# A change to a kernel

A Trainium2 kernel in Tile. Each change is traced through the code before it is run; then its result is given, and at the end why.

## The inputs

From the reference program:

~~~python
D_MODEL = 1024
BATCH = 1
SEQ = 512
DEPTH = 2
A_PATTERNS = ((128, 1), (512, 4), (2048, 16))
A_GROUPS = 3
A_HEADS = 8
A_HEAD_DIM = 64
A_WIDTH = A_HEADS * A_HEAD_DIM
A_BLOCK = 128
M_HEADS = 16
M_Q_LORA = 256
M_KV_LORA = 128
M_NOPE = 64
M_ROPE = 32
M_V = 64
M_WIDTH = M_HEADS * M_V
ROPE_THETA = 10000.0
Q_BLOCK = 128
REL_BUCKETS = 32
REL_MAX_DIST = 2048
N_BIAS_HEADS = A_GROUPS * A_HEADS
EPS = 1e-6
NEG_INF = -1e30
SPLIT_SIZES = (3 * A_GROUPS * A_WIDTH, A_WIDTH, M_Q_LORA, M_KV_LORA, M_ROPE, M_WIDTH, 2 * D_MODEL)
D_IN = sum(SPLIT_SIZES)
SPLIT_IDX = tuple(sum(SPLIT_SIZES[:i + 1]) for i in range(len(SPLIT_SIZES) - 1))
kernel_name = 'hybrid_dilated_mla_gated_block'
_drawn_inputs = setup_inputs
def setup_inputs(seed: int = 0) -> dict:
    key = jax.random.key(seed)
    ks = jax.random.split(key, 16)
    n = jax.random.normal
    f32 = jnp.float32
    x = n(ks[0], (BATCH, SEQ, D_MODEL), f32)
    c = n(ks[1], (BATCH, D_MODEL), f32)
    positions = jnp.broadcast_to(jnp.arange(SEQ, dtype=jnp.int32)[None], (BATCH, SEQ))
    w_ada = n(ks[2], (DEPTH, D_MODEL, 3 * D_MODEL), f32) * (0.5 * D_MODEL ** -0.5)
    b_ada = n(ks[3], (DEPTH, 3 * D_MODEL), f32) * 0.01
    norm_g = 1.0 + 0.01 * n(ks[4], (DEPTH, D_MODEL), f32)
    w_in = n(ks[5], (DEPTH, D_MODEL, D_IN), f32) * D_MODEL ** -0.5
    q_norm_g = 1.0 + 0.01 * n(ks[6], (DEPTH, M_Q_LORA), f32)
    w_uq = n(ks[7], (DEPTH, M_Q_LORA, M_HEADS * (M_NOPE + M_ROPE)), f32) * M_Q_LORA ** -0.5
    kv_norm_g = 1.0 + 0.01 * n(ks[8], (DEPTH, M_KV_LORA), f32)
    w_ukv = n(ks[9], (DEPTH, M_KV_LORA, M_HEADS * (M_NOPE + M_V)), f32) * M_KV_LORA ** -0.5
    w_out_a = n(ks[10], (DEPTH, A_WIDTH, D_MODEL), f32) * A_WIDTH ** -0.5
    w_out_b = n(ks[11], (DEPTH, M_WIDTH, D_MODEL), f32) * M_WIDTH ** -0.5
    w_o = n(ks[12], (DEPTH, D_MODEL, D_MODEL), f32) * D_MODEL ** -0.5
    rel_bias = n(ks[13], (REL_BUCKETS, N_BIAS_HEADS), f32) * 0.5
    final_norm_g = 1.0 + 0.01 * n(ks[14], (D_MODEL,), f32)
    return {'x': x, 'c': c, 'positions': positions, 'w_ada': w_ada, 'b_ada': b_ada, 'norm_g': norm_g,
            'w_in': w_in, 'q_norm_g': q_norm_g, 'w_uq': w_uq, 'kv_norm_g': kv_norm_g, 'w_ukv': w_ukv,
            'w_out_a': w_out_a, 'w_out_b': w_out_b, 'w_o': w_o, 'rel_bias': rel_bias, 'final_norm_g': final_norm_g}
def setup_inputs(seed=0):
    import zlib
    import numpy as np
    out = dict(_drawn_inputs(seed))
    spreads = {}
    factors = {'b_ada': 8.0,
     'norm_g': 8.0,
     'q_norm_g': 8.0,
     'w_uq': 2.794,
     'kv_norm_g': 8.0,
     'rel_bias': 4.104,
     'final_norm_g': 5.751}
    for name, (base, spread) in spreads.items():
        noise = np.random.default_rng([zlib.crc32(name.encode()), seed]).standard_normal(out[name].shape)
        drawn = base * np.exp(spread * noise) if base else spread * noise
        out[name] = __import__('jax').numpy.asarray(drawn.astype(out[name].dtype))
    for name, factor in factors.items():
        out[name] = (out[name] * factor).astype(out[name].dtype)
    return out
~~~

## The kernel

This version passes the check below.

~~~python
import math
from contextlib import ExitStack
import numpy as np
import concourse.bass as bass
import concourse.tile as tile
from concourse import mybir
from concourse._compat import with_exitstack
F32 = mybir.dt.float32
F32R = mybir.dt.float32r
I32 = mybir.dt.int32
AF = mybir.ActivationFunctionType
ALU = mybir.AluOpType
D = 1024
S = 512
DEPTH = 2
NT = 4
KC = 8
REL_BUCKETS = 32
REL_MAX_DIST = 2048
EPS = 1e-6
NEG = -1e30
MAGIC = 12582912.0
SA = 0.125
COL_Q, COL_K, COL_V = 0, 1536, 3072
COL_AZ = 4608
COL_CQ = 5120
COL_CKV = 5376
COL_KR = 5504
COL_MZ = 5536
COL_GATE = 6560
UW = 384
BW = UW + 512
INV_FREQ = [float.fromhex(t) for t in (
    '0x1.0000000000000p+0', '0x1.1feb340000000p-1', '0x1.43d1360000000p-2', '0x1.6c310e0000000p-3',
    '0x1.99999a0000000p-4', '0x1.ccab840000000p-5', '0x1.030dc60000000p-5', '0x1.235a720000000p-6',
    '0x1.47ae140000000p-7', '0x1.7089380000000p-8', '0x1.9e7c700000000p-9', '0x1.d22a500000000p-10',
    '0x1.0624de0000000p-10', '0x1.26d42c0000000p-11', '0x1.4b96c00000000p-12', '0x1.74eea60000000p-13')]
C_EYE, C_MASK, C_SEL, C_FREQ, C_SGN, C_W = 0, 128, 640, 768, 769, 770
def _t5_bucket(dist):
    exact = REL_BUCKETS // 2
    d = np.maximum(dist, 1).astype(np.float32)
    large = exact + (np.log(d / np.float32(exact)) / np.float32(math.log(REL_MAX_DIST / exact))
                     * np.float32(REL_BUCKETS - exact)).astype(np.int32)
    return np.where(dist < exact, dist, np.minimum(large, REL_BUCKETS - 1))
def _split12(v, n):
    out = []
    for _ in range(n - 1):
        m, e = math.frexp(v)
        p = math.ldexp(math.floor(m * 4096.0), e - 12)
        out.append(p)
        v -= p
    out.append(float(np.float32(v)))
    return out
def _consts():
    c = np.zeros((128, C_W), np.float32)
    c[:, C_EYE:C_EYE + 128] = np.eye(128, dtype=np.float32)
    tok = np.arange(128)
    c[:, C_MASK + 384:C_MASK + 512] = np.where(tok[None, :] <= tok[:, None], 0.0, NEG)
    r = np.arange(64)
    m = np.arange(128)
    c[:64, C_SEL:C_SEL + 128] = (r[:, None] % 32 == m[None, :] % 32)
    c[:64, C_FREQ] = np.array(INV_FREQ, np.float32)[r % 16]
    c[:64, C_SGN] = np.where((r >= 32) & (r < 48), -1.0, 1.0)
    oh = np.zeros((REL_BUCKETS, BW), np.float32)
    bm = np.zeros((24, BW), np.float32)
    for e in range(UW):
        j = 255 - e
        if 0 <= j <= 128:
            oh[_t5_bucket(np.array(j)), e] = 1.0
        else:
            bm[:, e] = NEG
    for g in (1, 2):
        for e in range(256):
            delta = 127 - e
            x = UW + 256 * (g - 1) + e
            if delta >= 0 and (g == 1 or delta % 4 == 0):
                oh[_t5_bucket(np.array(4 * delta)), x] = 1.0
            else:
                bm[:, x] = NEG
    return c, oh, bm
def f32(ap):
    return ap.bitcast(F32)
@with_exitstack
def trunk(ctx, tc, x, c, positions, w_ada, b_ada, norm_g, w_in, q_norm_g, w_uq, kv_norm_g, w_ukv,
          w_out_a, w_out_b, w_o, rel_bias, final_norm_g, cst, ohb, bmask, out):
    nc = tc.nc
    V, A, G, T = nc.vector, nc.scalar, nc.gpsimd, nc.tensor
    dma = nc.sync.dma_start
    cp = ctx.enter_context(tc.tile_pool(name="cp", bufs=1))
    sb = ctx.enter_context(tc.tile_pool(name="sb", bufs=1))
    dp = ctx.enter_context(tc.tile_pool(name="dp", bufs=1, space=bass.MemoryType.DRAM))
    ps = ctx.enter_context(tc.tile_pool(name="ps", bufs=1, space=bass.MemoryType.PSUM))
    BUFS = dict(hTh=8, hTl=8, stage=3, wh=3, wl=3, qh=4, ql=4, kh=4, kl=4, v=12, lat=6, p=8, ph=4, pl=4,
                pth=3, ptl=3, zs=2, yy=2, bias=3, acc=2, ahl=1)
    cnt = [0]
    def nm(s):
        cnt[0] += 1
        return f"{s}_{cnt[0]}"
    def t2(tag, dt=F32, shape=(128, 512)):
        return sb.tile(list(shape), dt, tag=tag, name=nm(tag), bufs=BUFS[tag])
    def small(shape, tag, bufs=2, dt=F32):
        return sb.tile(list(shape), dt, tag=tag, name=nm(tag), bufs=bufs)
    def bank(tag, dt=F32):
        return ps.tile([128, 512], dt, tag=tag, name=nm(tag), bufs=dict(pj=2, s=3, t=2, o=1)[tag])
    def mm(o, l, r, start, stop):
        T.matmul(o, l, r, start=start, stop=stop, skip_group_check=True)
    cs = cp.tile([128, C_W], F32, name="cs")
    dma(cs, cst)
    eye = cs[:, C_EYE:C_EYE + 128]
    mask = cs[:, C_MASK:C_MASK + 512]
    eye_r = cp.tile([128, 128], F32R, name="eye_r")
    V.tensor_copy(eye_r, eye)
    sel_r = cp.tile([64, 128], F32R, name="sel_r")
    V.tensor_copy(sel_r, cs[:64, C_SEL:C_SEL + 128])
    one_f = t2("acc", F32, (128, 128))
    V.memset(one_f, 1.0)
    one_r = cp.tile([128, 128], F32R, name="one_r")
    V.tensor_copy(one_r, one_f)
    one2 = one_r[:, 0:2]
    def col8(src, n):
        t = cp.tile([128, n], F32, name=nm("col"))
        dma(t, src.rearrange("(k p) -> p k", p=128))
        return t
    c_raw = col8(c[0], KC)
    cact = cp.tile([128, KC], F32, name="cact")
    A.activation(cact, c_raw, AF.Tanh, scale=0.5)
    V.tensor_scalar(cact, cact, 1.0, 0.5, ALU.add, ALU.mult)
    V.tensor_tensor(cact, cact, c_raw, ALU.mult)
    chl = cp.tile([128, KC, 2], F32R, name="chl")
    A.activation(chl[:, :, 0], cact, AF.Copy)
    V.tensor_tensor(chl[:, :, 1], cact, f32(chl[:, :, 0]), ALU.subtract)
    def split(dst_h, dst_l, src, lo=None):
        A.activation(dst_h, src, AF.Copy)
        (lo or G).tensor_tensor(dst_l, src, f32(dst_h), ALU.subtract)
    def load_w(src, nk, cols):
        st = sb.tile([128, 1024], F32, tag="stage", name=nm("stage"), bufs=BUFS["stage"])
        st = st[:, :nk * cols].rearrange("p (k c) -> p k c", k=nk)
        dma(st, src.rearrange("(k p) c -> p k c", p=128))
        return st
    def wpair(nk, cols):
        return tuple(sb.tile([128, 1024], F32R, tag=t, name=nm(t), bufs=BUFS[t])[:, :nk * cols]
                     .rearrange("p (k c) -> p k c", k=nk) for t in ("wh", "wl"))
    def wload(src, nk, cols):
        st = load_w(src, nk, cols)
        w = wpair(nk, cols)
        split(*w, st)
        return w
    def proj(o, w, rhs, nk, first=True):
        wh, wl = w
        for k in range(nk):
            xh, xl = rhs[k]
            mm(o, wh[:, k, :], xh, first and k == 0, False)
            mm(o, wl[:, k, :], xh, False, False)
            mm(o, wh[:, k, :], xl, False, k == nk - 1)
    def ada_cols(l, c0, dst, bcol, on_pe=False):
        st = load_w(w_ada[l][:, c0:c0 + 128], KC, 128)
        pj = bank("pj")
        if on_pe:
            wh, wl = wpair(KC, 128)
            split(wh, wl, st)
            for k in range(KC):
                mm(pj[:, 0:2], wh[:, k, :], chl[:, k, :], k == 0, False)
                mm(pj[:, 0:2], wl[:, k, :], chl[:, k, :], False, k == KC - 1)
            t = small([128, 2], "adt")
            V.tensor_copy(t, pj[:, 0:2])
            V.scalar_tensor_tensor(dst, t[:, 0:1], t[:, 1:2], bcol, ALU.add, ALU.add)
            return
        acc = t2("acc", F32, (128, 128))
        V.tensor_scalar(acc, st[:, 0, :], cact[:, 0:1], None, ALU.mult)
        for k in range(1, KC):
            V.scalar_tensor_tensor(acc, st[:, k, :], cact[:, k:k + 1], acc, ALU.mult, ALU.add)
        hl = t2("ahl", F32R, (128, 256))
        split(hl[:, :128], hl[:, 128:], acc)
        mm(pj[:, 0:2], hl[:, :128], one2, True, False)
        mm(pj[:, 0:2], hl[:, 128:], one2, False, True)
        V.tensor_tensor(dst, pj[:, 0:1], bcol, ALU.add)
    def rsqrt(v, n):
        vh = small([128, n], "rs_vh")
        V.tensor_scalar(vh, v, -0.5, None, ALU.mult)
        iy = small([128, n], "rs_i", dt=I32)
        V.tensor_scalar(iy, v.bitcast(I32), 1, None, ALU.arith_shift_right)
        y = small([128, n], "rs_y")
        V.tensor_scalar(y.bitcast(I32), iy, -1.0, float(0x5f3759df), ALU.mult, ALU.add)
        t = small([128, n], "rs_t")
        for _ in range(4):
            V.tensor_tensor(t, y, y, ALU.mult)
            V.tensor_tensor(t, t, vh, ALU.mult)
            V.scalar_tensor_tensor(y, t, 1.5, y, ALU.add, ALU.mult)
        return y
    def mean_sq_bc(tiles_groups, denoms):
        st = bank("pj")
        first = True
        ng = len(tiles_groups)
        for g, tiles in enumerate(tiles_groups):
            for i, xt in enumerate(tiles):
                sq = t2("p")
                V.tensor_tensor(sq, xt, xt, ALU.mult)
                sh, sl = t2("ph", F32R), t2("pl", F32R)
                split(sh, sl, sq)
                for t in range(NT):
                    o = st[:, 2 * (g * NT + t):2 * (g * NT + t) + 2]
                    mm(o, sh[:, 128 * t:128 * t + 128], one2, first, False)
                    mm(o, sl[:, 128 * t:128 * t + 128], one2, False, i == len(tiles) - 1)
                    first = False
        n = NT * ng
        v = small([128, n], "ms")
        for g in range(ng):
            V.tensor_scalar(v[:, g * NT:(g + 1) * NT],
                            st[:, 2 * g * NT:2 * (g + 1) * NT].rearrange("p (n t) -> p n t", t=2)[:, :, 0],
                            1.0 / denoms[g], EPS, ALU.mult, ALU.add)
        r = rsqrt(v, n)
        res = []
        for g in range(ng):
            bc = bank("pj")
            dh, dl = t2("ph", F32R), t2("pl", F32R)
            for t in range(NT):
                sl_ = slice(128 * t, 128 * t + 128)
                rc = r[:, g * NT + t:g * NT + t + 1]
                A.activation(dh[:, sl_], eye, AF.Copy, scale=rc)
                V.scalar_tensor_tensor(dl[:, sl_], eye, rc, f32(dh[:, sl_]), ALU.mult, ALU.subtract)
                mm(bc[:, sl_], one_r, dh[:, sl_], t == 0, False)
                mm(bc[:, sl_], one_r, dl[:, sl_], False, True)
            res.append(bc)
        return res
    def make_h(xT, Ac, Bc):
        bc, = mean_sq_bc([xT], [D])
        res = []
        for k in range(KC):
            u = t2("p")
            V.tensor_tensor(u, xT[k], bc, ALU.mult)
            hh, hl = t2("hTh", F32R), t2("hTl", F32R)
            A.activation(hh, u, AF.Identity, scale=Ac[:, k:k + 1], bias=Bc[:, k:k + 1])
            V.tensor_scalar(u, u, Ac[:, k:k + 1], Bc[:, k:k + 1], ALU.mult, ALU.add)
            G.tensor_tensor(hl, u, f32(hh), ALU.subtract)
            res.append((hh, hl))
        return res
    def ada_AB(l, first=False):
        ng = col8(norm_g[l], KC)
        bs = col8(b_ada[l][0:2 * D], 2 * KC)
        Ac = cp.tile([128, KC], F32, name=nm("Ac"))
        Bc = cp.tile([128, KC], F32, name=nm("Bc"))
        for i in range(KC):
            ada_cols(l, D + 128 * i, Ac[:, i:i + 1], bs[:, KC + i:KC + i + 1])
            V.scalar_tensor_tensor(Ac[:, i:i + 1], Ac[:, i:i + 1], 1.0, ng[:, i:i + 1], ALU.add, ALU.mult)
            ada_cols(l, 128 * i, Bc[:, i:i + 1], bs[:, i:i + 1], on_pe=first)
        return Ac, Bc
    def ada_gate(l):
        Gc = cp.tile([128, KC], F32, name=nm("Gc"))
        bs = col8(b_ada[l][2 * D:], KC)
        for i in range(KC):
            ada_cols(l, 2 * D + 128 * i, Gc[:, i:i + 1], bs[:, i:i + 1])
        V.tensor_scalar(Gc, Gc, 0.25, None, ALU.mult)
        return Gc
    XTAGS = ["qh", "ql", "kh", "kl"] * 2
    xT = [t2(t) for t in XTAGS]
    for t in range(NT):
        xs = sb.tile([128, 1024], F32, tag="stage", name=nm("stage"), bufs=BUFS["stage"])
        dma(xs, x[0, 128 * t:128 * t + 128, :])
        xh, xl = (a[:, 0, :] for a in wpair(1, D))
        split(xh, xl, xs)
        for k4 in range(2):
            pj = bank("pj")
            for i in range(4):
                k = 4 * k4 + i
                mm(pj[:, 128 * i:128 * i + 128], xh[:, 128 * k:128 * k + 128], eye_r, i == 0, False)
                mm(pj[:, 128 * i:128 * i + 128], xl[:, 128 * k:128 * k + 128], eye_r, False, True)
            for i in range(4):
                e = V.tensor_copy if i % 2 else A.copy
                e(xT[4 * k4 + i][:, 128 * t:128 * t + 128], pj[:, 128 * i:128 * i + 128])
    AB0 = ada_AB(0, True)
    bvec = dp.tile([24, BW], F32, name="bvec")
    btile = dp.tile([8, 128, 512], F32, name="btile")
    def build_bias():
        oh = sb.tile([128, 1024], F32, tag="stage", name=nm("stage"), bufs=BUFS["stage"])[:REL_BUCKETS, :BW]
        bm = sb.tile([128, 1024], F32, tag="stage", name=nm("stage"), bufs=BUFS["stage"])[:24, :BW]
        dma(oh, ohb)
        dma(bm, bmask)
        rb = cp.tile([REL_BUCKETS, 24], F32, name="rb")
        dma(rb, rel_bias)
        V.tensor_scalar(rb, rb, 1.0 / SA, None, ALU.mult)
        for c0 in range(0, BW, 512):
            n = min(512, BW - c0)
            pj = bank("pj")
            mm(pj[:24, :n], rb, oh[:, c0:c0 + n], True, True)
            V.tensor_tensor(bm[:, c0:c0 + n], bm[:, c0:c0 + n], pj[:24, :n], ALU.add)
        dma(bvec, bm)
        bv = bvec[:, :]
        for pq in range(4):
            src = bass.AP(tensor=bv.tensor, offset=bv.offset + 127 - pq, ap=[[BW, 8], [-4, 32], [1, 256]])
            dma(btile[:, 32 * pq:32 * pq + 32, 0:256], src)
        for g in (1, 2):
            src = bass.AP(tensor=bv.tensor, offset=bv.offset + 8 * g * BW + UW + 256 * (g - 1) + 127,
                          ap=[[BW, 8], [-1, 128], [1, 128]])
            dma(btile[:, :, 128 + 128 * g:256 + 128 * g], src)
    build_bias()
    TQe = cp.tile([128, 512], F32, name="TQe")
    TQo = cp.tile([128, 512], F32, name="TQo")
    def build_rope():
        pi_ = t2("yy", I32)
        dma(pi_[:64, :], positions[0:1, :].to_broadcast([64, S]))
        pos = t2("zs")[:64, :]
        V.tensor_copy(pos, pi_[:64, :])
        fr = cs[:64, C_FREQ:C_FREQ + 1]
        r = t2("yy")[:64, :]
        G.tensor_scalar(r, pos, fr, None, ALU.mult)
        e = t2("zs")[:64, :]
        k = t2("p")[:64, :]
        u = t2("p")[:64, :]
        big = _split12(2.0 * math.pi * 2048.0, 4)
        two = _split12(2.0 * math.pi, 4)
        G.memset(e, 0.0)
        for period, parts in ((2.0 * math.pi * 2048.0, big), (2.0 * math.pi, two)):
            G.tensor_scalar(k, r, 1.0 / period, None, ALU.mult)
            G.tensor_scalar(k, k, MAGIC, None, ALU.add)
            G.tensor_scalar(k, k, -MAGIC, None, ALU.add)
            for i, pt in enumerate(parts):
                G.tensor_scalar(u, k, -pt, None, ALU.mult)
                dst = r if i < 2 else e
                G.tensor_tensor(dst, dst, u, ALU.add)
        G.tensor_tensor(r, r, e, ALU.add)
        ab = t2("p")[:64, :]
        A.activation(ab[:32, :], r[:32, :], AF.Abs)
        V.tensor_scalar(ab[:32, :], ab[:32, :], -1.0, math.pi / 2, ALU.mult, ALU.add)
        lim = 3.1415925
        V.tensor_scalar(ab[32:64, :], r[32:64, :], lim, -lim, ALU.min, ALU.max)
        A.activation(TQo[:64, :], ab, AF.Sin, scale=cs[:64, C_SGN:C_SGN + 1])
        G.memset(TQo[64:128, :], 1.0)
        G.memset(TQe[0:64, :], 1.0)
        V.tensor_copy(TQe[64:128, :], TQo[0:64, :])
    build_rope()
    xd = dp.tile([KC, 128, 512], F32, name="xd")
    yd = dp.tile([12, 128, 512], F32, name="yd")
    def perm(ap, p):
        return ap.rearrange("d (t q a) -> d q t a", t=4, q=4)[:, p]
    def phase(ap, p):
        return ap.rearrange("d (i q) -> d q i", q=4)[:, p]
    def layer(l, xT, Ac, Bc, hooks):
        w = w_in[l]
        for k in range(KC):
            dma(xd[k], xT[k])
        hT = make_h(xT, Ac, Bc)
        xT.clear()
        def proj_tiles(col, cols, use):
            for i in range(cols // 128):
                wt = wload(w[:, col + 128 * i:col + 128 * i + 128], KC, 128)
                pj = bank("pj")
                proj(pj, wt, hT, KC)
                use(i, pj)
        def zgate(col):
            out_ = []
            def use(i, pj):
                z = t2("zs")
                A.activation(z, pj, AF.Tanh, scale=0.5)
                V.scalar_tensor_tensor(z, z, 1.0, pj, ALU.add, ALU.mult)
                out_.append(z)
            proj_tiles(col, 256, use)
            return out_
        def a_qk(j):
            res = []
            for g in range(3):
                pair = []
                for nm_, base in (("q", COL_Q), ("k", COL_K)):
                    col = base + 512 * g + 128 * j
                    wt = wload(w[:, col:col + 128], KC, 128)
                    pj = bank("pj")
                    proj(pj, wt, hT, KC)
                    h, lo = t2(nm_ + "h", F32R), t2(nm_ + "l", F32R)
                    src, dh, dl = pj, h, lo
                    if g > 0:
                        src = pj.rearrange("d (i q) -> d q i", q=4)
                        dh, dl = (a.rearrange("d (q i) -> d q i", q=4) for a in (h, lo))
                    elif nm_ == "q":
                        src = pj.rearrange("d (t a q) -> d t q a", t=4, q=4)
                        dh, dl = (a.rearrange("d (t q a) -> d t q a", t=4, q=4) for a in (h, lo))
                    A.activation(dh, src, AF.Copy)
                    V.tensor_tensor(dl, src, f32(dh), ALU.subtract)
                    pair.append((h, lo))
                res.append(pair)
            return res
        def v_evac(pj, n):
            v = t2("v", F32R)
            src = pj[:, :64 * n].rearrange("p (i e c) -> p i e c", e=2, c=64)
            b = v[:, :128 * n]
            hi = bass.AP(tensor=b.tensor, offset=b.offset, ap=[list(b.ap[0]), [256, n // 2], [192, 2], [1, 64]])
            lo0 = b[:, 64:128 * n]
            lo = bass.AP(tensor=b.tensor, offset=lo0.offset, ap=[list(b.ap[0]), [256, n // 2], [64, 2], [1, 64]])
            A.activation(hi, src, AF.Copy)
            V.tensor_tensor(lo, src, f32(hi), ALU.subtract)
            return v
        def a_v(half):
            res = []
            for g in range(3):
                col = COL_V + 512 * g + 256 * half
                ws = [wload(w[512 * i:512 * i + 512, col:col + 256], 4, 256) for i in range(2)]
                vt = []
                for t in range(NT):
                    pj = bank("pj")
                    o = pj[:, :256]
                    for k in range(KC):
                        xh, xl = hT[k]
                        wh, wl = ws[k // 4]
                        if g == 0:
                            ah, al = xh[:, 128 * t:128 * t + 128], xl[:, 128 * t:128 * t + 128]
                        else:
                            ah, al = phase(xh, t), phase(xl, t)
                        mm(o, ah, wh[:, k % 4, :], k == 0, False)
                        mm(o, al, wh[:, k % 4, :], False, False)
                        mm(o, ah, wl[:, k % 4, :], False, k == KC - 1)
                    vt.append(v_evac(pj, 4))
                res.append(vt)
            return res
        G0_BLOCKS = ((1, 0, 0, 256), (2, 0, 256, 256), (3, 1, 0, 256), (0, 1, 256, 128))
        def a_scores(j, e, qk, stat):
            r0 = slice(64 * e, 64 * e + 64)
            bt = t2("bias")
            dma(bt, btile[2 * j + e])
            m0, l0, m12, l12 = stat
            pieces = []
            def scores(o, g, qsl, ksl):
                (qh, ql), (kh, kl) = qk[g]
                mm(o, qsl(qh)[r0], ksl(kh)[r0], True, False)
                mm(o, qsl(qh)[r0], ksl(kl)[r0], False, False)
                mm(o, qsl(ql)[r0], ksl(kh)[r0], False, True)
            x0 = small([128, 4], "x0")
            x12 = small([128, 2, 4], "x12")
            nm0, nm12 = m0[:, e, :], m12[:, :, e, :]
            sp = [bank("s"), bank("s")]
            pp = [t2("p"), t2("p")]
            for qb, pc, c0, n in G0_BLOCKS:
                o = sp[pc][:, c0:c0 + n]
                k0 = 128 * (qb - 1) if n == 256 else 0
                scores(o, 0, lambda a: a[:, 128 * qb:128 * qb + 128], lambda a: a[:, k0:k0 + n])
                V.tensor_tensor_reduce(pp[pc][:, c0:c0 + n], o, bt[:, 256 - n:256], 1.0, -3e38,
                                       ALU.add, ALU.max, x0[:, qb:qb + 1])
            V.tensor_scalar(nm0, x0, -SA, None, ALU.mult)
            for qb, pc, c0, n in G0_BLOCKS:
                A.activation(pp[pc][:, c0:c0 + n], pp[pc][:, c0:c0 + n], AF.Exp, bias=nm0[:, qb:qb + 1],
                             scale=SA, accum_out=l0[:, e, qb:qb + 1])
            for g in (1, 2):
                o = bank("s")
                pt = t2("p")
                pp.append(pt)
                for p in range(4):
                    sl = slice(128 * p, 128 * p + 128)
                    scores(o[:, sl], g, lambda a: a[:, sl], lambda a: a[:, sl])
                    V.tensor_tensor_reduce(pt[:, sl], o[:, sl], bt[:, 128 + 128 * g:256 + 128 * g], 1.0, -3e38,
                                           ALU.add, ALU.max, x12[:, g - 1, p:p + 1])
                V.tensor_scalar(nm12[:, g - 1, :], x12[:, g - 1, :], -SA, None, ALU.mult)
                for p in range(4):
                    sl = slice(128 * p, 128 * p + 128)
                    A.activation(pt[:, sl], pt[:, sl], AF.Exp, bias=nm12[:, g - 1, p:p + 1],
                                 scale=SA, accum_out=l12[:, g - 1, e, p:p + 1])
            return pp
        def swap_blocks(dst, src, ns):
            for qb in range(4):
                for p in range(4):
                    G.tensor_copy(dst[32 * p:32 * p + 32, 0:ns, qb], src[32 * qb:32 * qb + 32, 0:ns, p])
        def a_factors(stat, e):
            m0_, l0_, m12_, l12_ = stat
            m0, l0 = m0_[:, e, :], l0_[:, e, :]
            m1, m2, l1, l2 = m12_[:, 0, e, :], m12_[:, 1, e, :], l12_[:, 0, e, :], l12_[:, 1, e, :]
            ml = small([128, 2, 4], "ml")
            V.tensor_tensor(ml[:, 0, :], m1, m2, ALU.min)
            ed = small([128, 2, 4], "ed")
            V.tensor_tensor(ed[:, 0, :], ml[:, 0, :], m1, ALU.subtract)
            V.tensor_tensor(ed[:, 1, :], ml[:, 0, :], m2, ALU.subtract)
            A.activation(ed, ed, AF.Exp)
            tl = small([128, 2, 4], "tl")
            V.tensor_tensor(tl, l12_[:, :, e, :], ed, ALU.mult)
            V.tensor_tensor(ml[:, 1, :], tl[:, 0, :], tl[:, 1, :], ALU.add)
            mn = small([128, 2, 4], "mn")
            swap_blocks(mn, ml, 2)
            M = small([128, 4], "M")
            V.tensor_tensor(M, m0, mn[:, 0, :], ALU.min)
            en = small([128, 2, 4], "en")
            V.tensor_tensor(en[:, 0, :], M, m0, ALU.subtract)
            V.tensor_tensor(en[:, 1, :], M, mn[:, 0, :], ALU.subtract)
            A.activation(en, en, AF.Exp)
            L = small([128, 2, 4], "L")
            V.tensor_tensor(L[:, 0, :], l0, en[:, 0, :], ALU.mult)
            V.tensor_tensor(L[:, 1, :], mn[:, 1, :], en[:, 1, :], ALU.mult)
            V.tensor_tensor(L[:, 0, :], L[:, 0, :], L[:, 1, :], ALU.add)
            V.reciprocal(L[:, 0, :], L[:, 0, :])
            f0 = small([128, 4], "f0")
            V.tensor_tensor(f0, en[:, 0, :], L[:, 0, :], ALU.mult)
            fn = small([128, 1, 4], "fn")
            V.tensor_tensor(fn[:, 0, :], en[:, 1, :], L[:, 0, :], ALU.mult)
            fp = small([128, 1, 4], "fp")
            swap_blocks(fp, fn, 1)
            f12 = small([128, 2, 4], "f12")
            V.tensor_tensor(f12[:, 0, :], ed[:, 0, :], fp[:, 0, :], ALU.mult)
            V.tensor_tensor(f12[:, 1, :], ed[:, 1, :], fp[:, 0, :], ALU.mult)
            return f0, f12
        evac_flip = [0]
        def evac(dst, src):
            evac_flip[0] ^= 1
            if evac_flip[0]:
                A.activation(dst, f32(src), AF.Copy)
            else:
                V.tensor_copy(dst, f32(src))
        def scaled_split(p, blocks):
            h, lo = t2("ph", F32R), t2("pl", F32R)
            for c0, n, f in blocks:
                sl = slice(c0, c0 + n)
                A.activation(h[:, sl], p[:, sl], AF.Copy, scale=f)
                V.scalar_tensor_tensor(lo[:, sl], p[:, sl], f, f32(h[:, sl]), ALU.mult, ALU.subtract)
            return h, lo
        def transposed(srcs):
            res = []
            n = 128 * len(srcs)
            for i, tag in enumerate(("pth", "ptl")):
                tp = bank("t", F32R)
                for b, s in enumerate(srcs):
                    T.transpose(tp[:, 128 * b:128 * b + 128], s[i], eye_r)
                pt = t2(tag, F32R)
                evac(pt[:, :n], tp[:, :n])
                res.append(pt)
            return res
        def cols(hl, c0):
            return tuple(a[:, c0:c0 + 128] for a in hl)
        def a_pv(e, pp, f0, f12, vt, hh):
            o = bank("o")
            vs = slice(128 * hh, 128 * hh + 128)
            def pv(osl, vtile, ptiles, c0, n, first, last):
                mm(osl, vtile[:, vs], ptiles[0][:, c0:c0 + n], first, False)
                mm(osl, vtile[:, vs], ptiles[1][:, c0:c0 + n], False, last)
            h0 = [scaled_split(pp[pc], [(c0, n, f0[:, qb:qb + 1]) for qb, pc_, c0, n in G0_BLOCKS if pc_ == pc])
                  for pc in range(2)]
            own = {0: cols(h0[1], 256), 1: cols(h0[0], 128), 2: cols(h0[0], 384), 3: cols(h0[1], 128)}
            prev = {1: cols(h0[0], 0), 2: cols(h0[0], 256), 3: cols(h0[1], 0)}
            pa = transposed([own[0], prev[1], own[1], prev[2]])
            pv(o[:, 0:256], vt[0][0], pa, 0, 256, True, False)
            pv(o[:, 128:384], vt[0][1], pa, 256, 256, False, False)
            pb = transposed([own[2], prev[3], own[3]])
            pv(o[:, 256:512], vt[0][2], pb, 0, 256, False, False)
            pv(o[:, 384:512], vt[0][3], pb, 256, 128, False, False)
            for g in (1, 2):
                hl = scaled_split(pp[1 + g], [(128 * p, 128, f12[:, g - 1, p:p + 1]) for p in range(4)])
                pt = transposed([cols(hl, 128 * p) for p in range(4)])
                for p in range(4):
                    pv(perm(o, p), vt[g][p], pt, 128 * p, 128, False, g == 2 and p == 3)
            return o
        def o_evac(y, e, o, reorder=False):
            d, r = (slice(0, 64), slice(64, 128)) if e == 0 else (slice(64, 128), slice(0, 64))
            yo, oa, ob = y[d, :], o[d, :], o[r, :]
            if reorder:
                yo = yo.rearrange("d (t a q) -> d t q a", t=4, q=4)
                oa, ob = (a.rearrange("d (t q a) -> d t q a", t=4, q=4) for a in (oa, ob))
            A.activation(yo, ob, AF.Copy)
            V.tensor_tensor(yo, oa, yo, ALU.add)
        def a_attn(j, qk, vt, z):
            stat = (small([128, 2, 4], "m0"), small([128, 2, 4], "l0"),
                    small([128, 2, 2, 4], "m12"), small([128, 2, 2, 4], "l12"))
            y = t2("yy")
            for e in range(2):
                pp = a_scores(j, e, qk, stat)
                f0, f12 = a_factors(stat, e)
                o = a_pv(e, pp, f0, f12, vt, 2 * (j % 2) + e)
                o_evac(y, e, o, True)
            G.tensor_tensor(y, y, z, ALU.mult)
            dma(yd[j], y)
        qk = a_qk(0)
        vt = a_v(0)
        z = zgate(COL_AZ)
        for j in range(4):
            a_attn(j, qk, vt, z[j % 2])
            if j < 3:
                qk = a_qk(j + 1)
            if j == 1:
                vt = a_v(1)
                z = zgate(COL_AZ + 256)
            hooks(f"a{j}")
        lat = []
        def lat_use(i, pj):
            t = t2("p")
            V.tensor_copy(t, pj)
            lat.append(t)
        proj_tiles(COL_CQ, 256, lat_use)
        proj_tiles(COL_CKV, 128, lat_use)
        gq = small([128, 2], "gq")
        dma(gq, q_norm_g[l].rearrange("(k p) -> p k", p=128))
        gkv = small([128, 1], "gkv")
        dma(gkv, kv_norm_g[l].rearrange("(k p) -> p k", p=128))
        bcs = mean_sq_bc([lat[0:2], lat[2:3]], [256, 128])
        latr = []
        for i in range(3):
            u = lat[i]
            V.scalar_tensor_tensor(u, u, gq[:, i:i + 1] if i < 2 else gkv, bcs[0 if i < 2 else 1], ALU.mult, ALU.mult)
            h, lo = t2("lat", F32R), t2("lat", F32R)
            split(h, lo, u)
            latr.append((h, lo))
        cqT, ckvT = latr[:2], latr[2:]
        st = load_w(w[:, COL_KR:COL_KR + 32], KC, 32)
        kwh, kwl = wpair(KC, 64)
        for d0, s0, n in ((0, 0, 32), (32, 16, 16), (48, 0, 16)):
            split(kwh[:, :, d0:d0 + n], kwl[:, :, d0:d0 + n], st[:, :, s0:s0 + n])
        pj = bank("pj")
        proj(pj[:64, :], (kwh, kwl), hT, KC)
        tk = t2("p")
        V.tensor_tensor(tk[:64, :], pj[:64, :], TQo[:64, :], ALU.mult)
        th, tl = t2("ph", F32R), t2("pl", F32R)
        split(th[:64, :], tl[:64, :], tk[:64, :])
        pj = bank("pj")
        mm(pj, sel_r, th[:64, :], True, False)
        mm(pj, sel_r, tl[:64, :], False, True)
        K = [(t2("kh", F32R), t2("kl", F32R)) for _ in range(4)]
        for e in range(4):
            d = slice(64, 128) if e % 2 == 0 else slice(0, 64)
            A.activation(K[e][0][d, :], pj[d, :], AF.Copy)
            V.tensor_tensor(K[e][1][d, :], pj[d, :], f32(K[e][0][d, :]), ALU.subtract)
        def m_weights(q):
            st = load_w(w_uq[l][:, 384 * q:384 * q + 384], 2, 384)
            uh, ul = (a[:, 0, :] for a in wpair(1, 1024))
            for k in range(2):
                sv = st[:, k, :].rearrange("p (i e c) -> p i e c", e=2, c=96)
                def put(off, pstep, s0, n):
                    dst = []
                    for ut in (uh, ul):
                        b = ut[:, 512 * k + off:]
                        dst.append(bass.AP(tensor=b.tensor, offset=b.offset, ap=[list(b.ap[0]), [256, 2], [pstep, 2], [1, n]]))
                    split(dst[0], dst[1], sv[:, :, :, s0:s0 + n])
                put(0, 192, 0, 64)
                put(64, 64, 64, 32)
                put(96, 64, 80, 16)
                put(112, 64, 64, 16)
            st2 = load_w(w_ukv[l][:, 512 * q:512 * q + 512], 1, 512)
            kh, kl = t2("bias", F32R), t2("bias", F32R)
            split(*(a.rearrange("p (s h c) -> p h s c", s=2, c=64) for a in (kh, kl)),
                  st2[:, 0, :].rearrange("p (h s c) -> p h s c", s=2, c=64))
            return uh, ul, kh, kl
        def m_v(kh, kl):
            vts = []
            ch, cl = ckvT[0]
            vh, vl = kh[:, 256:512], kl[:, 256:512]
            for t in range(NT):
                sl = slice(128 * t, 128 * t + 128)
                pj = bank("pj")
                o = pj[:, :256]
                mm(o, ch[:, sl], vh, True, False)
                mm(o, cl[:, sl], vh, False, False)
                mm(o, ch[:, sl], vl, False, True)
                vts.append(v_evac(pj, 4))
            return vts
        def m_k(i, kh, kl):
            ch, cl = ckvT[0]
            wh, wl = kh[:, 128 * i:128 * i + 128], kl[:, 128 * i:128 * i + 128]
            pj = bank("pj")
            mm(pj, wh, ch, True, False)
            mm(pj, wl, ch, False, False)
            mm(pj, wh, cl, False, True)
            for e in range(2):
                d = slice(0, 64) if e == 0 else slice(64, 128)
                kh_, kl_ = K[2 * i + e]
                A.activation(kh_[d, :], pj[d, :], AF.Copy)
                V.tensor_tensor(kl_[d, :], pj[d, :], f32(kh_[d, :]), ALU.subtract)
        def m_q(i, e, uh, ul):
            c0 = 256 * i + 128 * e
            pj = bank("pj")
            for k in range(2):
                xh, xl = cqT[k]
                a, b = uh[:, 512 * k + c0:512 * k + c0 + 128], ul[:, 512 * k + c0:512 * k + c0 + 128]
                mm(pj, a, xh, k == 0, False)
                mm(pj, b, xh, False, False)
                mm(pj, a, xl, False, k == 1)
            tq = t2("p")
            V.tensor_tensor(tq, pj, (TQe, TQo)[e], ALU.mult)
            h, lo = t2("qh", F32R), t2("ql", F32R)
            split(h, lo, tq)
            return h, lo
        M_BLOCKS = ((3, 0, 0), (2, 1, 0), (0, 1, 384), (1, 2, 0))
        MS = float(np.float32(96.0 ** -0.5))
        def m_head(q, vts, hh):
            qh, ql = q
            kh, kl = K[hh]
            m = small([128, 4], "mm")
            ls = small([128, 4], "ml_")
            nms = small([128, 4], "mn_")
            sp = [bank("s") for _ in range(3)]
            pp = [t2("p") for _ in range(3)]
            for qb, pc, c0 in M_BLOCKS:
                n = 128 * qb + 128
                o = sp[pc][:, c0:c0 + n]
                qs = slice(128 * qb, 128 * qb + 128)
                mm(o, qh[:, qs], kh[:, :n], True, False)
                mm(o, qh[:, qs], kl[:, :n], False, False)
                mm(o, ql[:, qs], kh[:, :n], False, True)
                pt = pp[pc][:, c0:c0 + n]
                V.tensor_tensor_reduce(pt, o, mask[:, 512 - n:512], 1.0, -3e38, ALU.add, ALU.max, m[:, qb:qb + 1])
                V.tensor_scalar(nms[:, qb:qb + 1], m[:, qb:qb + 1], -MS, None, ALU.mult)
                A.activation(pt, pt, AF.Exp, bias=nms[:, qb:qb + 1], scale=MS, accum_out=ls[:, qb:qb + 1])
            V.reciprocal(ls, ls)
            pcs = [scaled_split(pp[i], [(c0, 128 * qb + 128, ls[:, qb:qb + 1]) for qb, pc, c0 in M_BLOCKS if pc == i])
                   for i in range(3)]
            at = {qb: (pcs[pc], c0) for qb, pc, c0 in M_BLOCKS}
            o = bank("o")
            vs = slice(128 * hh, 128 * hh + 128)
            for kb in range(4):
                n = 512 - 128 * kb
                pt = transposed([cols(at[qb][0], at[qb][1] + 128 * kb) for qb in range(kb, 4)])
                mm(o[:, 128 * kb:], vts[kb][:, vs], pt[0][:, :n], kb == 0, False)
                mm(o[:, 128 * kb:], vts[kb][:, vs], pt[1][:, :n], False, kb == 3)
            return o
        for q in range(4):
            uh, ul, kh, kl = m_weights(q)
            vts = m_v(kh, kl)
            z = zgate(COL_MZ + 256 * q)
            for i in range(2):
                m_k(i, kh, kl)
                y = t2("yy")
                for e in range(2):
                    qt = m_q(i, e, uh, ul)
                    o = m_head(qt, vts, 2 * i + e)
                    o_evac(y, e, o)
                G.tensor_tensor(y, y, z[i], ALU.mult)
                dma(yd[4 + 2 * q + i], y)
            hooks(f"m{q}")
        tags = ["v"] * 12 + ["lat"] * 6 + ["qh", "ql", "kh", "kl"] + ["qh", "ql"]
        yr = []
        for i in range(12):
            y = t2("p")
            dma(y, yd[i])
            h, lo = t2(tags[2 * i], F32R), t2(tags[2 * i + 1], F32R)
            split(h, lo, y)
            yr.append((h, lo))
        yar, ymr = yr[:4], yr[4:]
        mr = []
        mtags = ["pth", "ptl"] * 3 + ["ph", "pl"] * 4 + ["p"] * 2
        for c2 in range(4):
            parts = []
            for gcol, wv, yv, tag in ((COL_GATE, w_out_a, yar, "zs"), (COL_GATE + D, w_out_b, ymr, "yy")):
                gs = []
                for i in range(2):
                    col = 256 * c2 + 128 * i
                    pj = bank("pj")
                    proj(pj, wload(w[:, gcol + col:gcol + col + 128], KC, 128), hT, KC)
                    g = t2(tag)
                    A.activation(g, pj, AF.Tanh, scale=0.5)
                    pj = bank("pj")
                    proj(pj, wload(wv[l][:, col:col + 128], len(yv), 128), yv, len(yv))
                    V.scalar_tensor_tensor(g, g, 1.0, pj, ALU.add, ALU.mult)
                    gs.append(g)
                parts.append(gs)
            for i in range(2):
                G.tensor_tensor(parts[0][i], parts[0][i], parts[1][i], ALU.add)
                ct = 2 * c2 + i
                h, lo = t2(mtags[2 * ct], F32R), t2(mtags[2 * ct + 1], F32R)
                split(h, lo, parts[0][i])
                mr.append((h, lo))
        xn = []
        Gc = hooks("gate")
        for ct in range(KC):
            xo = t2("bias")
            dma(xo, xd[ct])
            pj = bank("pj")
            proj(pj, wload(w_o[l][:, 128 * ct:128 * ct + 128], KC, 128), mr, KC)
            xt = t2(XTAGS[ct])
            V.scalar_tensor_tensor(xt, pj, Gc[:, ct:ct + 1], xo, ALU.mult, ALU.add)
            xn.append(xt)
        return xn
    ABs = {0: AB0}
    gates = {}
    for l in range(DEPTH):
        def hooks(where, l=l):
            if where == "a1":
                gates[l] = ada_gate(l)
            if where == "m1" and l + 1 < DEPTH:
                ABs[l + 1] = ada_AB(l + 1)
            if where == "gate":
                return gates[l]
        xT = layer(l, xT, ABs[l][0], ABs[l][1], hooks)
    gf = col8(final_norm_g, KC)
    bc, = mean_sq_bc([xT], [D])
    us = []
    ftags = ["v"] * 16
    for k in range(KC):
        u = t2("p")
        V.scalar_tensor_tensor(u, xT[k], gf[:, k:k + 1], bc, ALU.mult, ALU.mult)
        h, lo = t2("hTh", F32R), t2("hTl", F32R)
        split(h, lo, u)
        us.append((h, lo))
    for t in range(NT):
        for k4 in range(2):
            pj = bank("pj")
            for i in range(4):
                h, lo = us[4 * k4 + i]
                o = pj[:, 128 * i:128 * i + 128]
                mm(o, h[:, 128 * t:128 * t + 128], eye_r, i == 0, False)
                mm(o, lo[:, 128 * t:128 * t + 128], eye_r, False, True)
            ot = t2("p")
            V.tensor_copy(ot, pj)
            dma(out[0, 128 * t:128 * t + 128, 512 * k4:512 * k4 + 512], ot)
NAMES = ("x", "c", "positions", "w_ada", "b_ada", "norm_g", "w_in", "q_norm_g", "w_uq", "kv_norm_g", "w_ukv",
         "w_out_a", "w_out_b", "w_o", "rel_bias", "final_norm_g")
def kernel(**inputs):
    import concourse.bacc as bacc
    from concourse.bass_utils import run_bass_kernel_spmd
    cst, ohb, bm = _consts()
    feeds = {n: np.ascontiguousarray(inputs[n]) for n in NAMES}
    feeds.update(cst=cst, ohb=ohb, bmask=bm)
    nc = bacc.Bacc("TRN2", target_bir_lowering=False, num_devices=1)
    args = [nc.dram_tensor(f"in_{n}", a.shape, mybir.dt.from_np(a.dtype), kind="ExternalInput").ap()
            for n, a in feeds.items()]
    out = nc.dram_tensor("out_0", (1, S, D), F32, kind="ExternalOutput").ap()
    with tile.TileContext(nc) as tc:
        trunk(tc, *args, out)
    r = run_bass_kernel_spmd(nc, [{f"in_{n}": a for n, a in feeds.items()}], core_ids=[0])
    return r.results[0]["out_0"]
~~~

## The check

Each version is built for the chip and then run in the instruction-level simulator with its race detector on. The run must end, and the outputs must be finite and agree with the reference within bounds. A version can fail by a data race, a semaphore race, a deadlock, NaN or inf, wrong values, a read of memory that it has not written, or a refusal by the build. The simulator fills memory that was never written with NaN and refuses most reads of bytes that still belong to an earlier tile. Tile gives a tile its slot at its first write; tiles of one tag take their slots in the order in which the code first writes them, while other ready work may be reordered; a deadlock over slots is found when the kernel is built. The race detector takes semaphore waits and drains, with what follows from them, as order. Queue order serves between TensorE's matmuls and transposes, except in the row-tile case below; on another engine it does not order a compute instruction's write after an earlier compute instruction's read, whatever the distance. It also counts as data races, when nothing orders them, two engines on one PSUM bank and 32-partition quadrant, reads included; two matmuls from different row tiles of one tiling mode into one bank and quadrant; and two Pool instructions in which different Q7 cores both read or both write the same 16 partitions, the cores being counted from each operand's start partition. A wait on an engine's compute instruction covers its earlier compute instructions. Most reads of SBUF or PSUM bytes last written under another tensor's name are refused, padding included.

## Change 1, to the kernel above

~~~diff
--- before.py
+++ after.py
@@ -90,8 +90,8 @@
     sb = ctx.enter_context(tc.tile_pool(name="sb", bufs=1))
     dp = ctx.enter_context(tc.tile_pool(name="dp", bufs=1, space=bass.MemoryType.DRAM))
     ps = ctx.enter_context(tc.tile_pool(name="ps", bufs=1, space=bass.MemoryType.PSUM))
-    BUFS = dict(hTh=8, hTl=8, stage=3, wh=3, wl=3, qh=4, ql=4, kh=4, kl=4, v=12, lat=6, p=8, ph=4, pl=4,
-                pth=3, ptl=3, zs=2, yy=2, bias=3, acc=2, ahl=1)
+    BUFS = dict(hTh=8, hTl=8, stage=3, wh=3, wl=3, qh=4, ql=4, kh=4, kl=4, v=12, lat=6, p=7, ph=4, pl=4,
+                pth=3, ptl=3, zs=2, yy=2, gt=1, bias=3, acc=2, ahl=1)
     cnt = [0]
     def nm(s):
         cnt[0] += 1
@@ -302,7 +302,7 @@
         V.tensor_copy(pos, pi_[:64, :])
         fr = cs[:64, C_FREQ:C_FREQ + 1]
         r = t2("yy")[:64, :]
-        G.tensor_scalar(r, pos, fr, None, ALU.mult)
+        V.tensor_scalar(r, pos, fr, None, ALU.mult)
         e = t2("zs")[:64, :]
         k = t2("p")[:64, :]
         u = t2("p")[:64, :]
@@ -310,14 +310,14 @@
         two = _split12(2.0 * math.pi, 4)
         G.memset(e, 0.0)
         for period, parts in ((2.0 * math.pi * 2048.0, big), (2.0 * math.pi, two)):
-            G.tensor_scalar(k, r, 1.0 / period, None, ALU.mult)
-            G.tensor_scalar(k, k, MAGIC, None, ALU.add)
-            G.tensor_scalar(k, k, -MAGIC, None, ALU.add)
+            V.tensor_scalar(k, r, 1.0 / period, None, ALU.mult)
+            V.tensor_scalar(k, k, MAGIC, None, ALU.add)
+            V.tensor_scalar(k, k, -MAGIC, None, ALU.add)
             for i, pt in enumerate(parts):
-                G.tensor_scalar(u, k, -pt, None, ALU.mult)
+                V.tensor_scalar(u, k, -pt, None, ALU.mult)
                 dst = r if i < 2 else e
-                G.tensor_tensor(dst, dst, u, ALU.add)
-        G.tensor_tensor(r, r, e, ALU.add)
+                V.tensor_tensor(dst, dst, u, ALU.add)
+        V.tensor_tensor(r, r, e, ALU.add)
         ab = t2("p")[:64, :]
         A.activation(ab[:32, :], r[:32, :], AF.Abs)
         V.tensor_scalar(ab[:32, :], ab[:32, :], -1.0, math.pi / 2, ALU.mult, ALU.add)
@@ -327,9 +327,9 @@
         G.memset(TQo[64:128, :], 1.0)
         G.memset(TQe[0:64, :], 1.0)
         V.tensor_copy(TQe[64:128, :], TQo[0:64, :])
-    build_rope()
     xd = dp.tile([KC, 128, 512], F32, name="xd")
     yd = dp.tile([12, 128, 512], F32, name="yd")
+    gd = dp.tile([16, 128, 512], F32, name="gd")
     def perm(ap, p):
         return ap.rearrange("d (t q a) -> d q t a", t=4, q=4)[:, p]
     def phase(ap, p):
@@ -451,45 +451,44 @@
                     A.activation(pt[:, sl], pt[:, sl], AF.Exp, bias=nm12[:, g - 1, p:p + 1],
                                  scale=SA, accum_out=l12[:, g - 1, e, p:p + 1])
             return pp
-        def swap_blocks(dst, src, ns):
+        def swap_blocks(dst, src):
             for qb in range(4):
                 for p in range(4):
-                    G.tensor_copy(dst[32 * p:32 * p + 32, 0:ns, qb], src[32 * qb:32 * qb + 32, 0:ns, p])
-        def a_factors(stat, e):
-            m0_, l0_, m12_, l12_ = stat
-            m0, l0 = m0_[:, e, :], l0_[:, e, :]
-            m1, m2, l1, l2 = m12_[:, 0, e, :], m12_[:, 1, e, :], l12_[:, 0, e, :], l12_[:, 1, e, :]
-            ml = small([128, 2, 4], "ml")
-            V.tensor_tensor(ml[:, 0, :], m1, m2, ALU.min)
-            ed = small([128, 2, 4], "ed")
-            V.tensor_tensor(ed[:, 0, :], ml[:, 0, :], m1, ALU.subtract)
-            V.tensor_tensor(ed[:, 1, :], ml[:, 0, :], m2, ALU.subtract)
+                    V.tensor_copy(dst[32 * p:32 * p + 32, :, qb], src[32 * qb:32 * qb + 32, :, p])
+        def a_factors(stat):
+            m0, l0, m12, l12 = stat
+            ml = small([128, 4, 4], "ml")
+            mx, lx = ml[:, 0:2, :], ml[:, 2:4, :]
+            V.tensor_tensor(mx, m12[:, 0], m12[:, 1], ALU.min)
+            ed = small([128, 2, 2, 4], "ed")
+            V.tensor_tensor(ed[:, 0], mx, m12[:, 0], ALU.subtract)
+            V.tensor_tensor(ed[:, 1], mx, m12[:, 1], ALU.subtract)
             A.activation(ed, ed, AF.Exp)
-            tl = small([128, 2, 4], "tl")
-            V.tensor_tensor(tl, l12_[:, :, e, :], ed, ALU.mult)
-            V.tensor_tensor(ml[:, 1, :], tl[:, 0, :], tl[:, 1, :], ALU.add)
-            mn = small([128, 2, 4], "mn")
-            swap_blocks(mn, ml, 2)
-            M = small([128, 4], "M")
-            V.tensor_tensor(M, m0, mn[:, 0, :], ALU.min)
-            en = small([128, 2, 4], "en")
-            V.tensor_tensor(en[:, 0, :], M, m0, ALU.subtract)
-            V.tensor_tensor(en[:, 1, :], M, mn[:, 0, :], ALU.subtract)
+            tl = small([128, 2, 2, 4], "tl")
+            V.tensor_tensor(tl, l12, ed, ALU.mult)
+            V.tensor_tensor(lx, tl[:, 0], tl[:, 1], ALU.add)
+            mn = small([128, 4, 4], "mn")
+            swap_blocks(mn, ml)
+            M = small([128, 2, 4], "M")
+            V.tensor_tensor(M, m0, mn[:, 0:2, :], ALU.min)
+            en = small([128, 2, 2, 4], "en")
+            V.tensor_tensor(en[:, 0], M, m0, ALU.subtract)
+            V.tensor_tensor(en[:, 1], M, mn[:, 0:2, :], ALU.subtract)
             A.activation(en, en, AF.Exp)
-            L = small([128, 2, 4], "L")
-            V.tensor_tensor(L[:, 0, :], l0, en[:, 0, :], ALU.mult)
-            V.tensor_tensor(L[:, 1, :], mn[:, 1, :], en[:, 1, :], ALU.mult)
-            V.tensor_tensor(L[:, 0, :], L[:, 0, :], L[:, 1, :], ALU.add)
-            V.reciprocal(L[:, 0, :], L[:, 0, :])
-            f0 = small([128, 4], "f0")
-            V.tensor_tensor(f0, en[:, 0, :], L[:, 0, :], ALU.mult)
-            fn = small([128, 1, 4], "fn")
-            V.tensor_tensor(fn[:, 0, :], en[:, 1, :], L[:, 0, :], ALU.mult)
-            fp = small([128, 1, 4], "fp")
-            swap_blocks(fp, fn, 1)
-            f12 = small([128, 2, 4], "f12")
-            V.tensor_tensor(f12[:, 0, :], ed[:, 0, :], fp[:, 0, :], ALU.mult)
-            V.tensor_tensor(f12[:, 1, :], ed[:, 1, :], fp[:, 0, :], ALU.mult)
+            L = small([128, 2, 2, 4], "L")
+            V.tensor_tensor(L[:, 0], l0, en[:, 0], ALU.mult)
+            V.tensor_tensor(L[:, 1], mn[:, 2:4, :], en[:, 1], ALU.mult)
+            V.tensor_tensor(L[:, 0], L[:, 0], L[:, 1], ALU.add)
+            V.reciprocal(L[:, 0], L[:, 0])
+            fn = small([128, 2, 4], "fn")
+            V.tensor_tensor(fn, en[:, 1], L[:, 0], ALU.mult)
+            fp = small([128, 2, 4], "fp")
+            swap_blocks(fp, fn)
+            f0 = small([128, 2, 4], "f0")
+            V.tensor_tensor(f0, en[:, 0], L[:, 0], ALU.mult)
+            f12 = small([128, 2, 2, 4], "f12")
+            V.tensor_tensor(f12[:, 0], ed[:, 0], fp, ALU.mult)
+            V.tensor_tensor(f12[:, 1], ed[:, 1], fp, ALU.mult)
             return f0, f12
         evac_flip = [0]
         def evac(dst, src):
@@ -552,10 +551,10 @@
             stat = (small([128, 2, 4], "m0"), small([128, 2, 4], "l0"),
                     small([128, 2, 2, 4], "m12"), small([128, 2, 2, 4], "l12"))
             y = t2("yy")
+            pps = [a_scores(j, e, qk, stat) for e in range(2)]
+            f0, f12 = a_factors(stat)
             for e in range(2):
-                pp = a_scores(j, e, qk, stat)
-                f0, f12 = a_factors(stat, e)
-                o = a_pv(e, pp, f0, f12, vt, 2 * (j % 2) + e)
+                o = a_pv(e, pps[e], f0[:, e], f12[:, :, e], vt, 2 * (j % 2) + e)
                 o_evac(y, e, o, True)
             G.tensor_tensor(y, y, z, ALU.mult)
             dma(yd[j], y)
@@ -714,6 +713,13 @@
                 G.tensor_tensor(y, y, z[i], ALU.mult)
                 dma(yd[4 + 2 * q + i], y)
             hooks(f"m{q}")
+        for ct in range(16):
+            col = COL_GATE + 128 * (ct // 2) + D * (ct % 2)
+            pj = bank("pj")
+            proj(pj, wload(w[:, col:col + 128], KC, 128), hT, KC)
+            g = t2("gt")
+            A.activation(g, pj, AF.Tanh, scale=0.5)
+            dma(gd[ct], g)
         tags = ["v"] * 12 + ["lat"] * 6 + ["qh", "ql", "kh", "kl"] + ["qh", "ql"]
         yr = []
         for i in range(12):
@@ -727,14 +733,12 @@
         mtags = ["pth", "ptl"] * 3 + ["ph", "pl"] * 4 + ["p"] * 2
         for c2 in range(4):
             parts = []
-            for gcol, wv, yv, tag in ((COL_GATE, w_out_a, yar, "zs"), (COL_GATE + D, w_out_b, ymr, "yy")):
+            for a, wv, yv, tag in ((0, w_out_a, yar, "zs"), (1, w_out_b, ymr, "yy")):
                 gs = []
                 for i in range(2):
                     col = 256 * c2 + 128 * i
-                    pj = bank("pj")
-                    proj(pj, wload(w[:, gcol + col:gcol + col + 128], KC, 128), hT, KC)
                     g = t2(tag)
-                    A.activation(g, pj, AF.Tanh, scale=0.5)
+                    dma(g, gd[2 * (2 * c2 + i) + a])
                     pj = bank("pj")
                     proj(pj, wload(wv[l][:, col:col + 128], len(yv), 128), yv, len(yv))
                     V.scalar_tensor_tensor(g, g, 1.0, pj, ALU.add, ALU.mult)
@@ -761,6 +765,8 @@
     gates = {}
     for l in range(DEPTH):
         def hooks(where, l=l):
+            if where == "a0" and l == 0:
+                build_rope()
             if where == "a1":
                 gates[l] = ada_gate(l)
             if where == "m1" and l + 1 < DEPTH:
~~~

### Trace

1. The hunks, in order.
 - `BUFS`: `p` goes from 8 to 7 and a new tag `gt=1` appears.
 - `build_rope`: most arithmetic moves from `G` to `V`; the tags `yy`, `zs`, `p` stay.
 - The direct call `build_rope()` goes; the DRAM tile `gd` [16, 128, 512] is added.
 - `swap_blocks` moves to `V` and copies every middle index; `a_factors` handles both `e` at once, with tiles [128, 4, 4], [128, 2, 2, 4] and [128, 2, 4].
 - `a_attn`: both `a_scores` calls precede `a_factors` and both `a_pv`.
 - A gate loop of 16 runs before the `yd` reload: bank `pj`, tag `gt`, store to `gd[ct]`.
 - The output loop reads `gd` into `zs`/`yy` tiles instead of projecting.
 - `hooks`: `build_rope()` runs at `a0` of layer 0.

2. Space. `p` loses one tile of 512 fp32, 2 KiB per partition, and `gt` adds one. The small tiles grow by tens of bytes each. The growth is small; no sum is made here.

3. Shapes in `a_factors`. `m12` is [128, 2, 2, 4], so `m12[:, 0]` is [128, 2, 4], the same as `mx = ml[:, 0:2, :]`. `tl`, `l12` and `ed` are all [128, 2, 2, 4]. `lx` is [128, 2, 4]. `M` uses `m0` [128, 2, 4] and `mn[:, 0:2, :]`. `f0[:, e]` is [128, 4] and `f12[:, :, e]` is [128, 2, 4], which `a_pv` indexes as `f0[:, qb:qb+1]` and `f12[:, g - 1, p:p + 1]`. All agree.

4. `swap_blocks` on `V`: does the copy reach another partition legally? `dst[32 * p:32 * p + 32, :, qb]` takes one input, starting at quadrant `qb`, and writes quadrant `p`. The 16 pairs cover every (p, qb) of `mn`, and with 2 middle rows of `fp`. With a single SBUF input, the Trainium skill's VectorE hang clause, which needs two inputs in different quadrants, does not apply. Every byte of `mn` and `fp` is written before it is read.

5. Rope arithmetic on `V`: `pos`, `k`, `u`, `r`, `e` are all SBUF, partitions 0 to 63, same start. The operands are legal, and `fr` is a per-partition fp32 scalar. `G.memset(e, 0.0)` is ordered before the `V` adds by Tile's dependencies.

6. Gates: `gd[ct]` holds column block `ct // 2` of half `ct % 2`. The reader asks for `2 * (2 * c2 + i) + a`. For c2=0, i=0, a=0 that is 0, column `COL_GATE`; for c2=1, i=1, a=1 it is 7, column `COL_GATE + 128 * 3 + D`, as wanted (col = 384); for c2=3, i=1, a=1 it is 31? No: 2*(6+1)+1 = 15, block 7, half 1. All 16 are written before the reads, and the tracked DRAM tile orders load after store. One `gt` slot only serialises the loop on its store.

7. The `p` slots in `a_attn`. Could all the score tiles fit in 7? `pps = [a_scores(j, e, qk, stat) for e in range(2)]`. Each call has `pp = [t2("p"), t2("p")]`, and for g = 1 and 2 one `pt = t2("p")` with `pp.append(pt)`. So e=0 makes tiles 1 to 4, e=1 makes 5 to 8.

8. When is tile 1 released? Its last reader is `scaled_split(pp[pc], ...)` in `a_pv(0, ...)`, which takes `f0`. For tiles 3 and 4 it is `scaled_split(pp[1 + g], ...)`, which takes `f12`. None of tiles 1 to 7 has its last reader before `f0, f12 = a_factors(stat)`.

9. What does `a_factors` need? `V.tensor_tensor(mx, m12[:, 0], m12[:, 1], ALU.min)` reads both groups and both `e`, including `m12[:, 1, 1, :]`. That piece is written by `V.tensor_scalar(nm12[:, g - 1, :], x12[:, g - 1, :], -SA, ...)` for e=1, g=2, from an `x12` that `V.tensor_tensor_reduce(pt[:, sl], ...)` fills. Its output `pt` is tile 8, and that is also tile 8's first write.

10. The loop for j=0, with slots. Tiles 1 to 7 fill the 7 slots (assuming earlier `p` tiles, such as those of `make_h`, are gone). Tile 8's first write waits for one release. Every release waits for `f0` or `f12`; they wait for `mx` (through `ml`, `mn`, `M`, `en`, `L`); `mx` waits for tile 8. Could reordering open it? No: every edge is a data dependency or the slot itself, and no other tile with tag `p` stands between. With the old order, e=0's four tiles could be freed by its own `a_pv` before e=1's filled up. The chain is a closed cycle on every schedule.

11. The rope hook, second place. After j=0, `z` still holds `z[1]`, whose reader `G.tensor_tensor(y, y, z, ALU.mult)` belongs to j=1. `zs` has 2 slots. `pos` may take the slot of `z[0]`; `e` must wait for `z[1]`. `r` and then `ab`, a `p` tile, wait for `e` through `V.tensor_tensor(r, r, e, ALU.add)`. The score tiles of j=1 are first written after `ab` under tag `p`, and `z[1]` is released only after those scores. This is another slot cycle, independent of the first.

12. PSUM in `a_scores`: the tag `s` has 3 banks. Each call takes 2, then 1, then 1, each freed by its reduce, so eight requests pass through 3 banks. No cycle comes from there.

13. Weighing. Shapes, operands and the `gd` indices hold, so tracing reaches scheduling. There the eighth `p` tile of j=0 in layer 0 cannot get a slot, and the `zs` order at the `a0` hook would close a second cycle. Both are certain and of one kind; the first is met in the first `a_attn`. The forecast is a slot deadlock found when the kernel is built.

Verdict before the run: it deadlocks (chance of passing: 2 in 100).

### Result

The version deadlocked.

~~~text
DeadlockException: Deadlock detected!
Tile bias_602_3423 (needed by I-3424, InstDMACopy from kernel.py::416) is waiting for a slot of tag 'bias' of pool 'sb' (bufs=3); all of that tag's slots are held by bias_272_1561, bias_392_2181, bias_403_2256.
Tile p_282_1614 (needed by I-1618, InstCustomDveAnt from kernel.py::446) is waiting for a slot of tag 'p' of pool 'sb' (bufs=7); all of that tag's slots are held by p_266_1492, p_267_1493, p_269_1516, p_271_1539, p_277_1567, p_278_1568, p_280_1591.
Tile s_399_2210 (needed by I-2212, InstMatmult from kernel.py::106) is waiting for a slot of tag 's' of pool 'ps' (bufs=3); all of that tag's slots are held by s_281_1613, s_395_2185, s_396_2186.
Tile qh_479_2651 (needed by I-2653, InstActivation from kernel.py::375) is waiting for a slot of tag 'qh' of pool 'sb' (bufs=4); all of that tag's slots are held by qh_196_1002, qh_348_1956, qh_360_2026, qh_372_2096.
Tile pj_490_2696 (needed by I-2697, InstMatmult from kernel.py::106) is waiting for a slot of tag 'pj' of pool 'ps' (bufs=2); all of that tag's slots are held by pj_478_2626, pj_484_2661.
Tile kh_485_2686 (needed by I-2688, InstActivation from kernel.py::375) is waiting for a slot of tag 'kh' of pool 'sb' (bufs=4); all of that tag's slots are held by kh_202_1037, kh_354_1991, kh_366_2061, kh_378_2131.
Tile wh_506_2797 (needed by I-2799, InstActivation from kernel.py::133) is waiting for a slot of tag 'wh' of pool 'sb' (bufs=3); all of that tag's slots are held by wh_488_2692, wh_494_2727, wh_500_2762.
Tile stage_525_2954 (needed by I-2955, InstDMACopy from kernel.py::138) is waiting for a slot of tag 'stage' of pool 'sb' (bufs=3); all of that tag's slots are held by stage_505_2795, stage_511_2830, stage_514_2836.
If the tiles on a line above must be live at the same time, raise bufs= for their tag or give some of them another tag.
  line 810, in kernel: with tile.TileContext(nc) as tc:
~~~

## Trying a fix

Steps 7 to 10 found it: p_282_1614 is tile 8; p_266_1492 through p_280_1591 are the seven holders, against `bufs=7`. The repair tried here takes eight `p` slots without `gt`'s extra space, and rope placed after the last `z[1]` reader, which also mends step 11's cycle.

~~~diff
--- before.py
+++ after.py
@@ -91,6 +91,6 @@
     dp = ctx.enter_context(tc.tile_pool(name="dp", bufs=1, space=bass.MemoryType.DRAM))
     ps = ctx.enter_context(tc.tile_pool(name="ps", bufs=1, space=bass.MemoryType.PSUM))
-    BUFS = dict(hTh=8, hTl=8, stage=3, wh=3, wl=3, qh=4, ql=4, kh=4, kl=4, v=12, lat=6, p=7, ph=4, pl=4,
-                pth=3, ptl=3, zs=2, yy=2, gt=1, bias=3, acc=2, ahl=1)
+    BUFS = dict(hTh=8, hTl=8, stage=3, wh=3, wl=3, qh=4, ql=4, kh=4, kl=4, v=12, lat=6, p=8, ph=4, pl=4,
+                pth=3, ptl=3, zs=2, yy=2, bias=3, acc=2, ahl=1)
     cnt = [0]
     def nm(s):
@@ -718,5 +718,5 @@
             pj = bank("pj")
             proj(pj, wload(w[:, col:col + 128], KC, 128), hT, KC)
-            g = t2("gt")
+            g = t2("p")
             A.activation(g, pj, AF.Tanh, scale=0.5)
             dma(gd[ct], g)
@@ -766,5 +766,5 @@
     for l in range(DEPTH):
         def hooks(where, l=l):
-            if where == "a0" and l == 0:
+            if where == "a3" and l == 0:
                 build_rope()
             if where == "a1":
~~~

Eight `p` slots hold both score sets, and the gate tiles borrow `p` after the heads have finished. At `a3` every `z` has been read, and `TQo` is not needed earlier. The SBUF total equals the failing version's: about 212,500 of about 212,800 bytes per partition with tiles padded to 32 bytes, which is tight. The batched factors have not yet run, so values or space could still fail; neither looks likely. Chance of passing: 86 in 100.

The patched version passed the check.

The run confirms that eight `p` slots let this schedule build and pass; the patched version was not run on a chip. The patch cures the slot fault. It gives up the separate `gt` slot and the `a0` place for rope. The cause's "which also mends step 11's cycle" is false: `pos` frees its `zs` slot before `e` is first written. By the code `build_rope()` could stay at `a0`; no run tested that hunk alone.

## Why change 1 failed

The deciding rule is slot counting, from the code: when the last reader of every holder waits, directly or not, for the tile that asks for a slot, no order of the work helps. In the starting kernel `a_factors(stat, e)` and `a_pv` ran inside the loop over `e`, so four tiles could be freed before the next four had to exist, with `p=8` besides.

On a chip. The build stops while the instructions are being ordered, so no program exists and nothing reaches a chip.

The trace in hindsight. Steps 7 to 10 decided it. The message's list of holders settles step 10's assumption that earlier `p` tiles were gone.

Step 11 is false: "`e` must wait for `z[1]`". The only reader of `pos` is the line that writes `r`, and it comes before the first write of `e`. So `pos` gives up its `zs` slot and `e` takes that one, leaving `z[1]` alone. Step 13 is therefore false in "Both are certain": only the `p` cycle exists. The patched version moves `build_rope()` to `a3`, so its pass says nothing about rope at `a0`; the order of the lines does.

To carry over. When a change computes for both heads first and consumes afterwards, count the tiles of each tag live at the joint step against `bufs`. Before claiming a second slot cycle, find the last reader of every holder, since a short-lived tile may free its slot in time.
